# A change to a kernel

A Trainium2 kernel in raw Bass. Each change is traced through the code before it is run; then its result is given, and at the end why.

## The inputs

From the reference program:

~~~python
D_MODEL = 1024
BATCH = 1
SEQ = 512
DEPTH = 2
GRID_W = 64
CTX_LEN = 256
N_MIXERS = 2
N_FNET_LAYERS = (DEPTH + 1) // 2
N_RWKV_LAYERS = DEPTH // 2
N_VRES_LAYERS = N_RWKV_LAYERS - 1
FNET_GROUPS = 4
FNET_GROUP_DIM = D_MODEL // FNET_GROUPS
HEAD_SIZE = 64
N_HEADS = D_MODEL // HEAD_SIZE
D_DECAY_LORA = 64
D_AAA_LORA = 64
D_MV_LORA = 32
D_GATE_LORA = 128
N_DIRS = 2
N_EXPERTS = 16
D_EXPERT = 1024
CAPACITY_FACTOR = 2
NORM_EPS = 1e-6
LNX_EPS = 64e-5
HEAD_DIM = 64
N_GROUP_HEADS = 4
GROUP_WIDTH = N_GROUP_HEADS * HEAD_DIM
MIX_WIDTH = 4 * GROUP_WIDTH
MLA_Q_RANK = 256
MLA_KV_RANK = 128
MLA_NOPE = 64
MLA_ROPE = 32
MLA_V = 64
SWA_KV_HEADS = 2
SWA_WINDOW = 128
IDX_HEADS = 8
IDX_DIM = 32
DSA_TOPK = 256
FOX_HEADS = 4
D_FF = 4 * D_MODEL
ROPE_THETA = 10000.0
Q_BLOCK = 128
EPS = 1e-6
IN_WIDTH = sum(IN_SPLITS)
_drawn_inputs = setup_inputs
def setup_inputs(seed=0):
    out = dict(first_inputs(seed))
    for name, value in second_inputs(seed + 1).items():
        if name != "x":
            out[name + "_2"] = value
    return out
def setup_inputs(seed=0):
    import zlib
    import numpy as np
    out = dict(_drawn_inputs(seed))
    spreads = {}
    factors = {'ada_b': 3.033,
     'fnet_bo': 7.535,
     'rw_w1': 3.38,
     'rw_w2': 3.361,
     'rw_lnx_b': 8.0,
     'mla_q_norm_2': 8.0,
     'mla_kv_norm_2': 5.794,
     'swa_sinks_2': 8.0,
     'fox_b_f_2': 3.88}
    for name, (base, spread) in spreads.items():
        noise = np.random.default_rng([zlib.crc32(name.encode()), seed]).standard_normal(out[name].shape)
        drawn = base * np.exp(spread * noise) if base else spread * noise
        out[name] = __import__('jax').numpy.asarray(drawn.astype(out[name].dtype))
    for name, factor in factors.items():
        out[name] = (out[name] * factor).astype(out[name].dtype)
    return out
~~~

## The kernel

This version passes the check below. Parts that the changes do not touch are left out, as marked.

~~~python
import concourse.bass as bass
from concourse import mybir
from contextlib import ExitStack, contextmanager
import itertools
import math
import numpy as np
D = 1024
KT = D // 128
NX, NC = 512, 256
NE = 16
CAPX, CAPC = 2 * NX // NE, 2 * NC // NE
FILL = CAPX + CAPC
# ... lines 13 to 18 left out
CH, GC = 64, 4
NCH, NCX = (NX + NC) // CH, NX // CH
# ... lines 21 to 52 left out
assert _n <= 4096
PER = {
    "expert_ctx": dict(slab=12, fed=1),
    "expert": dict(slab=6, more=6, fed=1),
    "layer": dict(slab=24, filled=8, fed=0, asked=1, answered=0, nd=32, na=18, np=2),
    "ada": dict(slab=3, filled=3, fed=0, asked=0, answered=0),
}
RK_PE, RK_DVE, RK_ACT, RK_POOL = [], [], [], []
LV_DVE, LV_ACT, LV_POOL = [], [], []
EARLY = (4, 5)
for _d in range(2):
    _a = 1 - _d
    _z = [("z", _a, _j) for _j in range(1, 12)]
    _zs = lambda n: [_z.pop(0) for _ in range(min(n, len(_z)))]
    RK_PE += [("vt", 0), ("vt", 1)] if _d == 0 else []
    RK_PE += [("x0", _d, 0), ("pre", _a, 0), ("pre", _a, 1), ("x0", _d, 1), ("x0", _d, 2)] + _zs(1)
    RK_PE += [("mv", _d, 0)] + _zs(1) + [("mv", _d, 1)] + _zs(1) + [("mv", _d, 2)] + _zs(1)
    RK_PE += [("kn", 0)] * _d + _zs(_d) + [("kn", 1), ("var",)] * _d
    for _l in range(1, 6):
        _n = _l in (1, 5)
        RK_PE += [("T", _d, _l, 0), ("T", _d, _l, 1)] + _zs(_n) + [("T", _d, _l, 2), ("XX", _d, _l, 0)] + _zs(_n)
        RK_PE += [("XX", _d, _l, 1)] + _zs(_l == 5) + [("XX", _d, _l, 2)] + _zs(_n)
    RK_PE += [("gate",), ("bonus",)] * _d
    assert not _z
    RK_PE += [("sb", _a, 0), ("sk", _a, 0), ("wu", _d, 0), ("ba", _a, 0), ("kt", _a, 0), ("sb", _a, 1), ("sk", _a, 1)]
    RK_PE += [("wu", _d, 1), ("wu", _d, 2)] + ([] if _d else [("mean",)]) + [("ba", _a, 1), ("kt", _a, 1)]
    RK_PE += [("ar", _d, 0), ("kv", _d, 0), ("sb", _a, 2), ("sk", _a, 2), ("bc", _d, 0), ("ar", _d, 1), ("kv", _d, 1)]
    RK_PE += [("ba", _a, 2), ("kt", _a, 2), ("bc", _d, 1), ("y", _d, 1), ("kv", _d, 2), ("ar", _d, 2), ("bc", _d, 2), ("y", _d, 2)]
    RK_DVE += [("pp",)] if _d else []
# ... lines 82 to 89 stand in the diff
    RK_DVE += [("mt", _a, 1)] + ([] if _d else [("cen",)]) + [("ar", _d, 0), ("mt", _a, 2), ("bc", _d, 0)]
    RK_DVE += [("ar", _d, 1), ("bc", _d, 1), ("y", _d, 1), ("ar", _d, 2), ("bc", _d, 2), ("y", _d, 2), ("zi", _d)]
    RK_ACT += [] if _d else [("vt", 0), ("vt", 1)]
    RK_ACT += [("pw", _a), ("pa", _a), ("pwc", _a), ("pac", _a)] + [("kq",)] * _d
    RK_ACT += [("mv", _d, _b) for _b in range(3)] + [("kn", 0), ("kn", 1), ("var",)] * _d
# ... lines 95 to 101 stand in the diff
RK_BANK = {"vt": (0, 1), "x0": (2, 3, 2), "mv": (0, 1, 0), "kn": (1, 4), "var": (5,), "T": (2, 3, 2), "gate": (5,), "bonus": (6,), "mean": (6,),
           "sb": (4, 4, 4), "sk": (5, 5, 5), "ba": (0, 0, 0), "kt": (1, 1, 1), "wu": (2, 3, 2), "ar": (6, 6, 5)}
RK_READ = {}
for _name in RK_PE:
    _k, _rest = _name[0], _name[1:]
    if _k == "pre":
        RK_READ[_name] = {(6, 4)[_rest[1]]: [("act", (("pw", "pwc")[_rest[1]], _rest[0]))],
                          (7, 5)[_rest[1]]: [("act", (("pa", "pac")[_rest[1]], _rest[0]))]}
    elif _k == "XX":
        _pair = 4 * (_rest[2] % 2)
        RK_READ[_name] = {_pair: [("lva", _name)], _pair + 1: [("lva", _name)]} if _rest[1] < 5 else {(0, 4, 1)[_rest[2]]: [("lva", _name)]}
    elif _k == "z":
        RK_READ[_name] = {6: [("dve", _name)]} if _rest[1] < 11 else {}
        if _rest[1] == GC:
            RK_READ[_name][7] = [("dve", ("yf", _rest[0]))]
    elif _k == "kv":
        RK_READ[_name] = {(7, 3, 7)[_rest[1]]: [("dve", ("bc",) + _rest)]}
        if _rest[1]:
            RK_READ[_name][(None, 2, 4)[_rest[1]]] = [("dve", ("y",) + _rest)]
    elif _k in ("bc", "y"):
        RK_READ[_name] = {}
    else:
        _by = {"sb": ("act", ("nt",) + _rest), "sk": ("dve", ("mt",) + _rest), "mean": ("dve", ("cen",)), "gate": ("dve", ("res",))}
        _by.update({_q: ("dve", _name) for _q in ("x0", "ar", "bonus")}, T=("lvd", _name))
        RK_READ[_name] = {RK_BANK[_k][_rest[-1] if _rest else 0]: [_by.get(_k, ("act", _name))]}
RK_FREE, _last = {}, {}
for _before in (1, 0):
    for _name in RK_PE:
        RK_FREE[_name] = {_b: [(_e, _s, _was - _before) for _e, _s in _steps] for _b in RK_READ[_name] if _b in _last
# ... lines 131 to 138 left out
ATTENTION = [(_v, _i) for _v in VARIANTS for _i in range(NX // 128)]
# ... lines 140 to 159 left out
for _u in range(len(ATTENTION)):
    _more = _u + 1 < len(ATTENTION)
    AT_PE += [("T", _u, 0), ("T", _u, 1)] + [("L", _u + 1, 0), ("L", _u + 1, 1)] * _more + [("OT", _u - 1)] * (_u > 0)
    AT_PE += [("T", _u, 2), ("T", _u, 3)] + [("L", _u + 1, 2), ("L", _u + 1, 3)] * _more + [("A", _u)]
    AT_ACT += [("pt", _u, 0), ("pt", _u, 1)] + [("exp", _u + 1, 0), ("exp", _u + 1, 1)] * _more + [("ot", _u - 1)] * (_u > 0)
    AT_ACT += [("pt", _u, 2), ("pt", _u, 3)] + [("exp", _u + 1, 2), ("exp", _u + 1, 3)] * _more
    AT_DVE += [("red", _u + 1, _h) for _h in range(HEADS)] * _more + [("ev", _u)] + [("keep", 3)] * (_u == 3)
# ... lines 167 to 187 left out
    def next(self, *name):
        at = place_in(self.order, name)
        n, self.last = at - self.last, at
        assert n > 0, name
        return n
    def one(self, *name):
        n = self.next(*name)
        assert n == 1, name
        return n
# ... lines 197 to 241 left out
class Side:
# ... lines 243 to 250 left out
    def next(self, name):
        self.t[name].n += 1
        return self.t[name].at()
# ... lines 254 to 260 left out
    def next_bank(self):
        self.bank += 1
        return self.K.banks[(self.bank - 1) % self.width]
# ... lines 264 to 292 left out
def build(nc, slabs_d, vecs_d, tabs1_d, tabs2_d, aux_d, lora_d, x_d, ctx_d, out_d, kv_d):
# ... lines 294 to 298 left out
    with stack:
        def sb(name, shape):
# ... lines 301 to 303 left out
        ring = [sb(f"ring{s}", [128, KT, HALF]) for s in range(RING)]
        resx, resc = sb("resx", [128, KT, NX]), sb("resc", [128, KT, NC])
        hx, hc = sb("hx", [128, KT, NX]), sb("hc", [128, KT, NC])
        vecs, tabs1 = sb("vecs_sb", [128, NVEC]), sb("tabs1_sb", [128, NTAB1])
        mod = sb("mod", [128, 2, 6, KT, 2])
        mods = mod[:, :, :, :, :].rearrange("p l j k c -> p (l j k) c")
        cell = sb("cell", [1, 1])[:, :]
        tiny = sb("tiny", [128, 1])[:, :]
        work = sb("work", [128, WORK])
# ... lines 313 to 316 left out
        rk_pe, rk_dve, rk_act, rk_pool = (sem(n) for n in ("rk_pe", "rk_dve", "rk_act", "rk_pool"))
# ... lines 318 to 328 left out
        class K:
            wrong = set()
            banks = P
# ... lines 332 to 414 left out
        Rx, o = cut(work, 0, KT + 2, NX), (KT + 1) * NX
# ... lines 416 to 428 left out
        ktile, o = cut(work, o, 768), o + 768
# ... lines 430 to 436 left out
        ETs, o = cut(work, o, 4 * NCH), o + 4 * NCH
        diffs = [diff, cut(work, o - 4 * NCH - 2 * CH - 3 * NX, 768)]
        pp, o = cut(work, o, 10), o + 10
        lnx, o = cut(work, o, 2), o + 2
# ... lines 441 to 445 left out
        for names in (NT, MT, NT, MT):
            names.append(cut(work, o, NCH, CH))
            o += 768
        T = MT
        bd, o = cut(work, o, 768), o + 768
        kd, o = cut(work, o, 768), o + 768
# ... lines 452 to 454 left out
        Ex, o = cut(work, o, NX), o + NX
        XX, o = cut(work, o, 2, NCH, CH), o + 2 * 768
        NL, o = cut(work, o, NCH, CH), o + 768
        WU, o = cut(work, o, NCH, 2 * CH), o + 2 * 768
        Vt, o = cut(work, o, NCH, CH), o + 768
        kn, o = cut(work, o, 768), o + 768
        ksum, o = cut(work, o, NX), o + NX
        ksr, o = cut(work, o, NX), o + NX
# ... lines 463 to 465 left out
        lw65, Lx65, Rev65 = (z.rearrange("p (c n) -> p c n", c=NCH) for z in (lw, Lx, Rev))
# ... lines 467 to 470 left out
        for z in (hxf, ring_a):
            o = 0
            for names, *shape in ((BK, NCH, 2 * CH), (AM, NCH, 2 * CH), (QB, NCX, CH), (QK, NCX, CH)):
                names.append(cut(z, o, *shape))
                o += math.prod(shape)
        ar = [cut(ring_b, at, NCH, 2 * CH) for at in (0, 1536)]
        E3 = ring_b[:, 3072:3840]
        BA = [z[:, 0:2 * NCH * 2 * CH].rearrange("p (h c n) -> p h c n", h=2, c=NCH)[:, :, :, 0:CH] for z in (hxf, ring_a)]
        Z = [Zs[:, d * CH:(d + 1) * CH] for d in range(2)]
        ETd, ETa = ([ETs[:, (2 * q + d) * NCH:(2 * q + d + 1) * NCH] for d in range(2)] for q in range(2))
        At, Bc, Rt = [], [], []
        for z in (hcf, rcf):
            At.append(z[:, 0:768].rearrange("p (c n) -> p c n", c=NCH))
            Bc.append(z[:, 768:1536].rearrange("p (c n) -> p c n", c=NCH))
            Rt.append(z[:, 1536:2048].rearrange("p (c n) -> p c n", c=NCX))
# ... lines 486 to 497 left out
        S, o = cut(work, o, HEADS, NX), o + HEADS * NX
# ... lines 499 to 569 left out
        CHAIN = [tuple(range(NCH)), (3, 2, 1, 0) + tuple(range(NCH - 1, 3, -1))]
# ... lines 571 to 591 left out
        CHUNKED = "p (c n) -> p c n"
        def rk_done(engine, p, *name):
            order = {"pe": RK_PE, "dve": RK_DVE, "act": RK_ACT, "pool": RK_POOL}[engine]
            return {"pe": rk_pe, "dve": rk_dve, "act": rk_act, "pool": rk_pool}[engine], rk_count(order, p, name)
# ... lines 596 to 603 left out
        def _(sp):
# ... lines 605 to 617 left out
            def experts(l, first, apart):
                ahead = RING if l == 0 else 2 * RING
                others = {1: ("act", "g0"), 3: ("dve", "hid0"), 5: ("act", "g1"), 7: ("dve", "hid1"), 10: ("dve", "ys0"), 11: ("dve", "ys1")}
                def pair(i, last=False):
                    by_pe = 0
                    for q in range(12):
# ... lines 624 to 635 left out
                        elif not last or q < 9:
# ... lines 637 to 659 left out
            def load_keys(p):
                sp.dma_start(ktile, kv_d[0, p]).then_inc(k_loaded, 16)
# ... lines 662 to 669 left out
            with sp.Fori(0, KT) as p:
                sp.wait_ge(*rk_done("dve", p, "ksr"))
# ... lines 672 to 687 left out
        def _(pe):
# ... lines 689 to 1079 left out
            def banks(p, *name, after=()):
                front, back = isinstance(p, int) and p < 0, isinstance(p, int) and p == KT
                freed = [(engine, before) + step for steps in RK_FREE[name].values() for engine, step, before in steps
                         if not (front and (step[0] in ("bonus", "res", "mv") or engine == "act" and step in RK_ACT[:RK_ACT.index(("pw", 0))])) and not (back and step[0] != "z")]
                for engine in ("dve", "act", "pool"):
                    order = {"dve": RK_DVE, "act": RK_ACT, "pool": RK_POOL}[engine]
                    last = max(((-step[1], place_in(order, step[2:])) for step in list(after) + freed if step[0] == engine), default=None)
                    if last:
                        pe.wait_ge(*rk_done(engine, p + last[0], *order[last[1] - 1]))
                for engine, order in (("lvd", LV_DVE), ("lva", LV_ACT), ("lvp", LV_POOL)):
                    last = max(((-step[1], place_in(order, step[2:])) for step in list(after) + freed if step[0] == engine), default=None)
                    if last and p + last[0] >= 0:
                        pe.wait_ge(*lv_done(engine, p + last[0], *order[last[1] - 1]))
                pe.sem_inc(pe_steps)
                return [P[b] for b in RK_READ[name]]
            def chunks(b):
                return range(GC * b, GC * b + GC)
            def first_levels(p, d, *groups):
                for b in groups:
                    out, = banks(p, "x0", d, b, after=[("lvp", 0, "nl", d, b)])
# ... lines 1100 to 1102 left out
            def turned_values(p):
                pe.wait_ge(v_loaded, p * 16 + 16)
                for h, cc in enumerate((range(0, 8), range(8, NCH))):
                    out, = banks(p, "vt", h)
# ... lines 1107 to 1109 left out
            def lora_products(p, d):
                if d == 0:
                    pe.wait_ge(k_loaded, p * 32 + 64)
                for h, (at, n) in enumerate(((NC, NX), (0, NC))):
                    outw, outa = banks(p, "pre", d, h)
                    pe.matmul(outw[:, 0:n], wa2[two[d], 0:128], HW[two[d], at:at + n], start=True, stop=True)
                    pe.matmul(outa[:, 0:n], wa2[two[1 - d], 128:256], HA[two[1 - d], at:at + n], start=True, stop=True).then_inc(rk_pe, rk.next("pre", d, h))
            def key_sums(p, h):
                at, n = ((0, NC), (NC, NX))[h]
                out, = banks(p, "kn", h, after=[("act", 0, "kq")])
                mm(out[:, 0:n], headones, kn[:, at:at + n], 0, 1).then_inc(rk_pe, rk.next("kn", h))
            def head_sums(p, name, x, engine, step):
                out, = banks(p, name, after=[(engine, 0) + step])
                mm(out[:, :], headones, x, 0, 1).then_inc(rk_pe, rk.next(name))
            def gate_product(p):
                pe.wait_ge(g_loaded, p * 16 + 16)
                out, = banks(p, "gate", after=[("act", 0, "var")])
                mm(out[:, :], g2p, HG, 0, 1).then_inc(rk_pe, rk.next("gate"))
            def values_in(p, d, b):
                out, = banks(p, "mv", d, b, after=[("act", 0, "vt", 1), ("dve", 1 - d, "mt", d, b)])
# ... lines 1130 to 1144 left out
            def level_t(p, d, l, b):
                banks(p, "T", d, l, b, after=[("lva", 0, "XX", d, l - 1, b)] if l > 1 else [("lvp", 0, "ni", d, b), ("dve", 0, "x0", d, b)])
                level_products(d, l, b).then_inc(rk_pe, rk.one("T", d, l, b))
            def level_x(p, d, l, b):
                banks(p, "XX", d, l, b, after=[("lvd", 0, "T", d, l, b)])
                double_products(d, l, b).then_inc(rk_pe, rk.one("XX", d, l, b))
            def middle_levels(p, d):
                xx, ts = (lv_count(order, p, (name, d, 2, 0)) for order, name in ((LV_ACT, "XX"), (LV_DVE, "T")))
                with pe.Fori(0, 3) as i:
                    for b in range(3):
                        pe.wait_ge(lv_act, i * 3 + (xx - 3 + b))
                        if b == 2:
                            pe.wait_ge(lv_dve, i * 3 + ts)
                        pe.sem_inc(pe_steps)
                        level_products(d, 2, b).then_inc(rk_pe, 1)
                    for b in range(3):
                        pe.wait_ge(lv_dve, i * 3 + (ts + b))
                        if b == 2:
                            pe.wait_ge(lv_act, i * 3 + xx)
                        pe.sem_inc(pe_steps)
                        double_products(d, 2, b).then_inc(rk_pe, 1)
                for l in range(2, 5):
                    for name in ("T", "XX"):
                        for b in range(3):
                            rk.one(name, d, l, b)
            def chain(p, d, j):
                c = CHAIN[d][j]
                out = banks(p, "z", d, j, after=[("dve", d, "zi", d) if j == 1 else ("dve", 0, "z", d, j - 1)]
                             + [("dve", d, "yf", 1 - d)] * (j == GC))
                if c >= GC:
                    m = heads2(P[7][:, CH * (c - GC):CH * (c - GC + 1)], Z[d], Rt[d][:, c - GC, :])
                if j < NCH - 1:
                    m = heads2(out[0][:, 0:CH], At[d][:, c, :], Z[d])
# ... lines 1178 to 1184 stand in the diff
                    mk = heads2(outk[:, q * 128:q * 128 + n], kd[:, c * CH:(c + 1) * CH], ar[d][:, c, 0:n], across=True)
                mb.then_inc(rk_pe, rk.next("sb", d, b))
                mk.then_inc(rk_pe, rk.one("sk", d, b))
            def turned_keys(p, d, b):
                outb, = banks(p, "ba", d, b)
                outk, = banks(p, "kt", d, b)
                for q, c in enumerate(chunks(b)):
                    turn2(outb[:, q * CH:(q + 1) * CH], bd[:, c * CH:(c + 1) * CH])
                    mb = turn2(outb[:, 256 + q * CH:256 + (q + 1) * CH], ar[d][:, c, 0:CH])
                    mk = turn2(outk[:, q * CH:(q + 1) * CH], kd[:, c * CH:(c + 1) * CH], across=True)
                mb.then_inc(rk_pe, rk.next("ba", d, b))
                mk.then_inc(rk_pe, rk.one("kt", d, b))
            def inverse_times(p, d, b):
                out, = banks(p, "wu", d, b, after=[("lva", 0, "XX", d, 5, b), ("act", 0, "mv", d, b)])
                for q, c in enumerate(chunks(b)):
                    m = heads2(out[:, q * 128:(q + 1) * 128], XT[:, c, :], AM[d][:, c, :])
                m.then_inc(rk_pe, rk.one("wu", d, b))
            def other_term(outs, d, b, q, part):
                c = GC * b + q
                if part == 0:
                    return heads2(outs[0][:, q * CH:(q + 1) * CH], BK[d][:, c, CH:128], Vt[:, c, :], first=q == 0, last=False, across=True)
                return heads2(outs[1][:, q * CH:(q + 1) * CH], Vt[:, c, :], QK[d][:, c - GC, :], first=q == 0, last=False, across=True)
            def chunk_products(p, d, b, beside=None):
                out, = banks(p, "ar", d, b, after=[("act", 0, "wu", d, b)] + [("pool", 1 - d, "qm", d, b)] * (b > 0))
                if beside is not None:
                    others = banks(p, "kv", d, beside)
                for q, c in enumerate(chunks(b)):
                    m = heads2(out[:, q * 128:q * 128 + CH], WU[:, c, 0:CH], BK[d][:, c, 0:CH])
                    if beside is not None:
# ... lines 1214 to 1218 left out
                m.then_inc(rk_pe, rk.one("ar", d, b))
                if beside is not None:
                    mo.then_inc(rk_pe, rk.one("kv", d, beside))
            def chunk_sums(p, d, b, beside=None):
                outs = [P[n] for n in RK_READ["kv", d, b]]
                pe.wait_ge(*rk_done("pe", p, "kv", d, b))
                if beside is not None:
                    others = banks(p, "kv", d, beside)
# ... lines 1227 to 1248 left out
            for p in range(KT):
                for d in range(2):
# ... lines 1251 to 1290 left out
                    else:
                        gate_product(p)
                        head_sums(p, "bonus", ksr, "dve", ("ksr",))
# ... lines 1294 to 1313 left out
            for j in range(1, NCH):
# ... lines 1315 to 1321 left out
            dense_summed([(Rx[:, 1:KT + 1, :], NX)], [(sqx3, P[7], NX)], 2)
# ... lines 1323 to 1330 left out
            def at_ready(l, *name, after=()):
                for engine, order in (("dve", AT_DVE), ("act", AT_ACT)):
                    last = max((place_in(order, step[1:]) for step in list(after) + AT_FREE.get(name, []) if step[0] == engine), default=0)
# ... lines 1334 to 1340 left out
            with me.loop("layer", 2) as l:
# ... lines 1342 to 1351 left out
                def rotated(name):
                    out = at_ready(l, "rot", name, after=[("dve", "u", name)])
                    mm(out[:, :], tab2(f"rot{TURN[name][2]}"), sines[TURNED.index(name) % 3], 0, 1).then_inc(at_pe, ak.one("rot", name))
                def index_scores(i, half):
                    n = 128 * (i + 1)
                    for h in range(4 * half, 4 * half + 4):
                        out = at_ready(l, "ix", i, h, after=[("dve", "r", "cki")])
                        rows = slice(32 * (h % 4), 32 * (h % 4) + 32)
                        mm(out[:, 0:n], Fm[rows, 10 + h // 4, 128 * i:128 * i + 128], Fm[rows, 17, 0:n], 0, 1).then_inc(at_pe, ak.one("ix", i, h))
                def low_rank(j):
                    out = at_ready(l, "uq", j, after=[("dve", "nrm")])
# ... lines 1363 to 1368 left out
                def forgets(h):
                    out = at_ready(l, "fg", h, after=[("dve", "lf", 2)])
# ... lines 1371 to 1373 left out
                def logits(u, pair):
# ... lines 1375 to 1378 left out
                    for h in pair:
                        outs.append(at_ready(l, "L", u, h, after=[("dve", "keep", i)] * (v == "dsa" and i > 0)))
# ... lines 1381 to 1393 left out
                def turned(u, h):
                    v, i = ATTENTION[u]
                    k0, k1 = span(v, i)
                    out = at_ready(l, "T", u, h, after=[("act", "exp", u, h)])
# ... lines 1398 to 1400 left out
                def times_values(u, h):
# ... lines 1402 to 1404 left out
                    out = at_ready(l, "A", u, after=[("act", "pt", u, h)])
# ... lines 1406 to 1409 left out
                def turned_rows(u):
                    out = at_ready(l, "OT", u, after=[("dve", "ev", u)])
# ... lines 1412 to 1441 left out
                for j, tiles in enumerate(((0, 1), (2,))):
                    out = at_ready(l, "ss", j, after=[("act", "x", "ackv")])
# ... lines 1444 to 1469 left out
                for tt in range(4):
# ... lines 1471 to 1475 left out
                    elif tt == 1:
                        forgets(0)
                        forgets(1)
                    elif tt == 2:
# ... lines 1480 to 1498 left out
                at_ready(l, after=[("act", "x", "dk1"), ("dve", "r", "ck1")])
# ... lines 1500 to 1580 left out
        def _(act):
# ... lines 1582 to 1695 left out
            for what, half in WIDE:
                for b, m4, at, n in wide(what, half):
                    f = 4 * half + m4
                    dst = Rx[:, 1 + f, :] if what == "r" else {"k": Kst, "v": Vst}[what][:, f, at:at + n]
# ... lines 1700 to 1705 left out
            ONE = lambda z, n=GC: z.rearrange(CHUNKED, c=n)
            def copied(p, dst, src, *name):
                act.wait_ge(*rk_done("pe", p, *({"nt": "sb"}.get(name[0], name[0]),) + name[1:]))
                act.activation(dst, src, ACT.Copy).then_inc(rk_act, rk.next(*name))
            def turned_values(p):
                copied(p, Vt[:, 0:8, :], ONE(rk_bank("vt", 0)[:, :], 8), "vt", 0)
                copied(p, Vt[:, 8:NCH, :], ONE(rk_bank("vt", 1)[:, 0:256]), "vt", 1)
            def squared_keys(p):
                act.wait_ge(k_loaded, p * 32 + 64)
                act.activation(kn, ktile, ACT.Square, scale=pp[:, 4:5]).then_inc(rk_act, rk.next("kq"))
            def sigmoids(p, d):
                act.wait_ge(*(rk_done("dve", p, "pp") if d == 0 else rk_done("pool", p - 1, "kds", 0)))
                for h, (names, lo, hi) in enumerate(((("pw", "pa"), GC, NCH), (("pwc", "pac"), 0, GC))):
# ... lines 1719 to 1721 left out
                    act.activation(lw65[:, lo:hi, 1:65], bw[:, 0:n].rearrange(CHUNKED, c=hi - lo), ACT.Sigmoid, bias=pp[:, d:d + 1]).then_inc(rk_act, rk.next(names[0], d))
                    act.activation(bd[:, lo * CH:hi * CH], ba[:, 0:n], ACT.Sigmoid, bias=pp[:, 2 + d:3 + d]).then_inc(rk_act, rk.next(names[1], d))
            def key_factors(p, d):
                act.wait_ge(*rk_done("act", p, "pac", d))
                act.activation(kd, bd, ACT.Identity, bias=pp[:, 9:10], scale=pp[:, 5:6]).then_inc(rk_act, rk.next("ka", d))
# ... lines 1727 to 1729 left out
            def key_logs(p):
                logs(p, kn[:, 0:NC], rk_bank("kn", 0)[:, 0:NC], eps[:, 0:1], 1.0, "kn", 0)
                logs(p, kn[:, NC:768], rk_bank("kn", 1)[:, :], eps[:, 0:1], 1.0, "kn", 1)
            def key_roots(p):
                act.wait_ge(*rk_done("act", p, "kn", 1))
                act.activation(kn, kn, ACT.Exp, scale=-0.5).then_inc(rk_act, rk.next("kr"))
# ... lines 1736 to 1743 left out
            def affine(p):
                act.wait_ge(*rk_done("dve", p, "yn"))
                act.activation(Yc, Yc, ACT.Identity, bias=lnx[:, 1:2], scale=lnx[:, 0:1]).then_inc(rk_act, rk.next("aff"))
            def decays(p, d):
                act.wait_ge(*rk_done("dve", p, "scan", d))
                incl, excl = (Lx65[:, :, 1:65], Lx65[:, :, 0:64]) if d == 0 else (Rev65[:, :, 0:64], Rev65[:, :, 1:65])
                act.activation(lw65[:, :, 1:65], excl, ACT.Exp, scale=DECAY)
                act.activation(Ex.rearrange(CHUNKED, c=NCX), incl[:, GC:NCH, :], ACT.Exp, scale=DECAY)
                act.activation(ETa[d].unsqueeze(2), Lx65[:, :, 64:65], ACT.Exp, scale=DECAY)
                act.activation(E3.rearrange(CHUNKED, c=NCH), incl, ACT.Exp, scale=-DECAY).then_inc(rk_act, rk.next("exps", d))
            def score_copy(p, d, b):
                if b:
                    act.wait_ge(*rk_done("pe", p, "sb", d, b))
                    act.activation(QB[d][:, GC * b - GC:GC * b, :], ONE(rk_bank("sb", d, b)[:, :])[:, :, CH:128], ACT.Copy)
                copied(p, NT[d][:, GC * b:GC * b + GC, :], ONE(rk_bank("sb", d, b)[:, :])[:, :, 0:CH], "nt", d, b)
# ... lines 1759 to 1956 left out
        def _(v):
# ... lines 1958 to 2219 left out
            for turn, (what, half) in enumerate(WIDE):
                for k in range(KT):
# ... lines 2222 to 2225 left out
                    elif turn:
# ... lines 2227 to 2234 left out
            def r_of(slot):
                return Rx[:, bass.ds(slot, 1), :].rearrange("p a b -> p (a b)")
            def parameters(p):
# ... lines 2238 to 2240 left out
                v.drain()
                v.tensor_scalar(column(9), column(5), -1.0, 1.0, ALU.mult, ALU.add).then_inc(rk_dve, rk.next("pp"))
            def totals(p, d):
                v.wait_ge(*rk_done("act", p - 1 if d == 0 else p, "exps", d))
                v.tensor_copy(ETd[d], ETa[d]).then_inc(rk_dve, rk.one("et", d))
            def first_levels(p, d):
                for b in range(3):
                    v.wait_ge(*rk_done("pe", p, "x0", d, b))
                    v.tensor_tensor(X[:, GC * b:GC * b + GC, :], rk_bank("x0", d, b)[:, 0:256].rearrange(CHUNKED, c=GC),
                                    bc(eye2.unsqueeze(1), 128, GC, CH), ALU.add).then_inc(rk_dve, rk.one("x0", d, b))
            def level(p, d, l, b):
                v.wait_ge(*rk_done("pe", p, "T", d, l, b))
                v.tensor_tensor(T[d][:, GC * b:GC * b + GC, :], rk_bank("T", d, l, b)[:, 0:256].rearrange(CHUNKED, c=GC),
                                bc(levels[:, 1 - d, l, :].unsqueeze(1), 128, GC, CH), ALU.mult).then_inc(lv_dve, 1)
            def chain(p, d, j):
                v.wait_ge(*rk_done("pe", p, "z", d, j))
                if j < NCH - 1:
                    c = CHAIN[d][j]
                    v.scalar_tensor_tensor(Z[d], rk_bank("z", d, j)[:, 0:CH], ETd[d][:, c:c + 1], Bc[d][:, c, :], ALU.mult, ALU.add).then_inc(rk_dve, rk.next("z", d, j))
                else:
                    v.tensor_tensor(Y, Y, P[7][:, :], ALU.add).then_inc(rk_dve, rk.next("yf", d))
            def scan(p, d):
                v.wait_ge(*rk_done("act", p, "pac", d))
                m = v.tensor_tensor_scan(Lx, tab("chunk"), lw, 0.0, ALU.mult, ALU.add)
                if d == 1:
                    v.drain()
                    m = v.tensor_tensor(Rev65, bc(Lx65[:, :, 64:65], 128, NCH, 65), Lx65, ALU.subtract)
                m.then_inc(rk_dve, rk.next("scan", d))
# ... lines 2269 to 2291 stand in the diff
                incl_d = bc(tab("incl")[:, d * CH:(d + 1) * CH].unsqueeze(1), 128, GC, CH)
                v.wait_ge(*rk_done("pe", p, "sk", d, b))
                p3 = rk_bank("sk", d, b)[:, :].rearrange(CHUNKED, c=GC)
                if b:
                    v.tensor_tensor(QK[d][:, xb, :], p3[:, :, CH:128], incl_d, ALU.mult)
                v.tensor_tensor(MT[d][:, cs_, :], p3[:, :, 0:CH], bc(tab("strict")[:, d * CH:(d + 1) * CH].unsqueeze(1), 128, GC, CH), ALU.mult).then_inc(rk_dve, rk.next("mt", d, b))
            def centred(p):
                v.wait_ge(*rk_done("pe", p, "mean"))
                v.scalar_tensor_tensor(Yc, rk_bank("mean")[:, :], -1.0 / CH, Y, ALU.mult, ALU.add).then_inc(rk_dve, rk.next("cen"))
            def normed(p):
                v.wait_ge(*rk_done("act", p, "rs"))
                v.tensor_tensor(Yc, Yc, sqs, ALU.mult).then_inc(rk_dve, rk.next("yn"))
            def with_bonus(p):
                v.wait_ge(*rk_done("act", p, "aff"))
                v.tensor_tensor(Yc, Yc, bonus, ALU.add).then_inc(rk_dve, rk.next("res1"))
            def gated(p):
                v.wait_ge(*rk_done("pe", p, "gate"))
                v.wait_ge(*rk_done("dve", p, "res1"))
                v.tensor_tensor(r_of(p), Yc, rk_bank("gate")[:, :], ALU.mult).then_inc(rk_dve, rk.next("res"))
            def bonuses(p):
                v.wait_ge(*rk_done("pe", p, "bonus"))
                v.tensor_tensor(bonus, rk_bank("bonus")[:, :], vtile[:, NC:768], ALU.mult).then_inc(rk_dve, rk.one("bonus"))
            def transitions(p, d, b):
                cs_, xb = slice(GC * b, GC * b + GC), slice(GC * b - GC, GC * b)
                v.wait_ge(*rk_done("pe", p, "ar", d, b))
                p3 = rk_bank("ar", d, b)[:, :].rearrange(CHUNKED, c=GC)
                if b:
                    v.tensor_tensor(Rt[d][:, xb, :], p3[:, :, CH:128], ar[d][:, cs_, CH:128], ALU.add)
                v.tensor_tensor(At[d][:, cs_, :], p3[:, :, 0:CH], bc(eye2.unsqueeze(1), 128, GC, CH), ALU.add).then_inc(rk_dve, rk.one("ar", d, b))
            def additions(p, d, b):
                cs_ = slice(GC * b, GC * b + GC)
                v.wait_ge(*rk_done("pe", p, "bc", d, b))
                p3 = rk_bank("kv", d, b)[:, 0:256].rearrange(CHUNKED, c=GC)
                v.tensor_tensor(Bc[d][:, cs_, :], p3, bc(ETd[d][:, cs_].unsqueeze(2), 128, GC, CH), ALU.mult).then_inc(rk_dve, rk.one("bc", d, b))
                if b:
                    v.wait_ge(*rk_done("pe", p, "y", d, b))
                    p2 = P[list(RK_READ["kv", d, b])[1]][:, 0:256]
                    y = Y[:, 256 * (b - 1):256 * b]
                    if d == 0:
                        v.tensor_copy(y, p2).then_inc(rk_dve, rk.one("y", d, b))
                    else:
                        v.tensor_tensor(y, y, p2, ALU.add).then_inc(rk_dve, rk.one("y", d, b))
            def first_state(p, d):
                v.wait_ge(*rk_done("dve", p, "bc", d, 2))
                v.tensor_copy(Z[d], Bc[d][:, CHAIN[d][0], :]).then_inc(rk_dve, rk.one("zi", d))
            v.wait_ge(k_loaded, 32)
            for z in (Y, Rx[:, 0, :], lnx, lnxn, pp, bonus, lw, Yc, sqs, Zs, ETs):
                v.memset(z, 0.0)
            v.memset(eps[:, 0:1], 1e-12)
            v.memset(eps[:, 1:2], 64e-5)
            v.drain()
# ... lines 2343 to 2352 stand in the diff
            for p in range(KT):
                for d in range(2):
                    a = 1 - d
                    if d == 1:
                        parameters(p)
                    totals(p, d)
                    first_levels(p, d)
                    for j in range(1, EARLY[d] + 1):
                        chain(p, a, j)
                    steps = iter(range(EARLY[d] + 1, NCH))
                    for l in range(1, 6):
                        level(p, d, l, 0)
                        level(p, d, l, 1)
                        if l in (1, 5):
                            chain(p, a, next(steps))
                        level(p, d, l, 2)
                        if l in (1, 5):
# ... lines 2370 to 2377 stand in the diff
                            chain(p, a, next(steps))
                        if l == 5 and d == 0:
# ... lines 2380 to 2391 stand in the diff
                                v.tensor_copy(lnx, lnxn).then_inc(rk_dve, rk.one("lnx"))
                            else:
                                weighted_keys(p)
                    if d == 1:
                        gated(p)
                        bonuses(p)
                    masked_scores(p, a, 0)
                    masked_scores(p, a, 1)
                    if d == 0:
                        centred(p)
                    transitions(p, d, 0)
                    masked_scores(p, a, 2)
                    additions(p, d, 0)
                    for b in (1, 2):
                        transitions(p, d, b)
                        additions(p, d, b)
                    first_state(p, d)
                assert rk.rest() == 0
            for j in range(1, NCH):
                chain(KT, 1, j)
            centred(KT)
            normed(KT)
            with_bonus(KT)
            gated(KT)
            v.wait_ge(*rk_done("pool", KT - 1, "qm", 0, 2))
            v.drain().then_inc(slab_used, 2)
            me.first_bank()
            me.width = 7
# ... lines 2420 to 2628 left out
        def _(pool):
# ... lines 2630 to 2652 left out
                    if k > 1:
                        pool.drain()
                    pool.wait_ge(norm_act, me.t["na"].at(k + 1))
                    for sq in parts:
                        m = pool.tensor_tensor(sq[:, 0, :], sq[:, 0, :], sq[:, k, :], ALU.add)
                return m
            me.t["na"].n = 1 + 2 * KT
            squares_summed(range(1, KT - 1), [sqx, sqc]).then_inc(squares_added, 1)
            pool.wait_ge(rows_stored, 96)
            with pool.Fori(0, NE // 2) as i:
                pool.wait_ge(index_ready, i + 1)
                pool.sem_inc(pool_steps)
                pool.indirect_dma_start(rowsx, None, rows_d, bass.IndirectOffsetOnAxis(index[:, 0:1], 0)).then_inc(gathered, 16)
                pool.indirect_dma_start(rowsc, None, rows_d, bass.IndirectOffsetOnAxis(index[0:2 * CAPC, 1:2], 0)).then_inc(gathered, 16)
            def late_biases(first, n, j):
                rows, m = mods[:, first:first + n, :], mod[:, 1, 3 * j + 1, :, :]
                gain = norm_g[:, 1, j, :].unsqueeze(2).to_broadcast([128, KT, 2])
                pool.tensor_tensor(rows, rows, vec("ada_b")[:, first:first + n].unsqueeze(2).to_broadcast([128, n, 2]), ALU.add)
                pool.drain()
                pool.tensor_tensor(m, m, gain, ALU.mult)
                pool.drain()
                pool.tensor_tensor(m, m, gain, ALU.add).then_inc(late_ready, 1)
            pool.wait_ge(late_placed, 2)
            late_biases(48, 24, 0)
            pool.wait_ge(late_placed, 4)
            late_biases(72, 24, 1)
            rk = Steps(RK_POOL)
            def masked_scores(p, d, b):
                xb = slice(GC * b - GC, GC * b)
# ... lines 2682 to 2695 stand in the diff
            for p in range(KT):
                for d in range(2):
                    before = p - 1 if d == 0 else p
                    for b in range(3):
                        cs_ = slice(GC * b, GC * b + GC)
                        pool.wait_ge(*rk_done("act", before, "wu", 1 - d, b))
                        pool.wait_ge(*rk_done("act", before, "nt", d, b))
                        pool.tensor_tensor(NL[:, cs_, :], NT[d][:, cs_, :], levels[:, d, 0, :].unsqueeze(1).to_broadcast([128, GC, CH]), ALU.mult)
                        pool.drain()
                        pool.tensor_tensor(XT[:, cs_, :], NL[:, cs_, :], eye2.unsqueeze(1).to_broadcast([128, GC, CH]), ALU.add).then_inc(lv_pool, 1)
                    for b in range(3):
                        cs_ = slice(GC * b, GC * b + GC)
                        pool.tensor_tensor(NT[d][:, cs_, :], NT[d][:, cs_, :], tab("strict")[:, d * CH:(d + 1) * CH].unsqueeze(1).to_broadcast([128, GC, CH]), ALU.mult)
                    pool.drain()
# ... lines 2710 to 2717 stand in the diff
            me.t["na"].n = 3 * (1 + 2 * KT)
            squares_summed(range(1, KT - 1), [sqx3]).then_inc(squares_added, 1)
            me.t["slab"].n = SLABS - 2 * LAYER_SLABS - NE * EXPERT_SLABS // 2
            me.t["na"].n += 2 * (1 + 2 * KT)
            with me.loop("layer", 2) as l:
                me.t["slab"].n += 8
                me.t["na"].n += 1
                squares_summed(range(1, KT - 1), [sq2]).then_inc(squares_added, 1)
                me.t["na"].n += KT + 1
                def sums(a, s1, s2, s3, s4):
                    pool.tensor_tensor(s3, a["a11"], a["a21"], ALU.subtract).then_inc(ff_pool, 1)
                    pool.tensor_tensor(s1, a["a21"], a["a22"], ALU.add).then_inc(ff_pool, 1)
                    pool.drain()
                    pool.tensor_tensor(s2, s1, a["a11"], ALU.subtract).then_inc(ff_pool, 1)
                    pool.drain()
                    pool.tensor_tensor(s4, a["a12"], s2, ALU.subtract).then_inc(ff_pool, 1)
                for c in range(2):
                    for sl in range(4):
                        pool.wait_ge(slab_loaded[me.slot()], me.landed())
                        w = me.next_slab()
                        for q in range(2):
                            n = 12 * c + 2 * sl + q
                            if n < 2:
                                pool.wait_ge(ff_turned, l * 4 + 1)
                            else:
                                pool.wait_ge(ff_pe, l * FF + (n - 1 if sl else 12 * c))
                            sums(up_weights(w, q), *(z[q] for z in sum_up))
                    for j in range(4):
                        n = 12 * c + 8 + j
# ... lines 2747 to 2926 left out
~~~

## The check

Each version is built for the chip and then run in the instruction-level simulator with its race detector on. The run must end, and the outputs must be finite and agree with the reference within bounds. A version can fail by a data race, a semaphore race, a deadlock, NaN or inf, wrong values, a read of memory that it has not written, or a refusal by the build. The simulator fills memory that was never written with NaN and refuses most reads of bytes that still belong to an earlier tile. The race detector takes semaphore waits and drains, with what follows from them, as order. Queue order serves between TensorE's matmuls and transposes, except in the row-tile case below; on another engine it does not order a compute instruction's write after an earlier compute instruction's read, whatever the distance. It also counts as data races, when nothing orders them, two engines on one PSUM bank and 32-partition quadrant, reads included; two matmuls from different row tiles of one tiling mode into one bank and quadrant; and two Pool instructions in which different Q7 cores both read or both write the same 16 partitions, the cores being counted from each operand's start partition. A wait on an engine's compute instruction covers its earlier compute instructions. Most reads of SBUF or PSUM bytes last written under another tensor's name are refused, padding included.

## Change 1, to the kernel above

~~~diff
--- before.py
+++ after.py
@@ -82,8 +82,7 @@
     _z = [("z", _a, _j) for _j in range(1, 11)] + [("yf", _a)]
     RK_DVE += [("et", _d)] + [("x0", _d, _b) for _b in range(3)] + _zs(EARLY[_d])
     for _l in range(1, 6):
-        _more = {1: [[("scan", _a)], [("kkn",)] * _d], 2: [[("kdk", _a), ("bdk", _a)], [("ksm", _a)] + [("yn",)] * _d],
-                 3: [[("ara", _a)], [("arr", _a)]], 4: [[], [("res1",), ("lnx",)] if _d else [("ksr",)]], 5: [[], []]}[_l]
+        _more = {1: [[("scan", _a)], [("kkn",)] * _d], 2: [[("yn",)] * _d, []], 3: [[("ara", _a)], []], 4: [[], [("res1",), ("lnx",)] if _d else [("ksr",)]], 5: [[], []]}[_l]
         RK_DVE += _zs(_l in (1, 5)) + _zs(_l in (1, 5)) + _more[0] + _zs(_l in (1, 5)) + _more[1] + _zs(_l == 5)
     assert not _z
     RK_DVE += [("res",), ("bonus",)] * _d + [("mt", _a, 0)]
@@ -95,7 +94,7 @@
     RK_ACT += [("ka", _a)] + [("kr",), ("rs",)] * _d + [("exps", _a)] + [("aff",)] * _d
     RK_ACT += [("nt", _a, 0), ("wu", _d, 0), ("ba", _a, 0), ("kt", _a, 0), ("nt", _a, 1), ("wu", _d, 1), ("wu", _d, 2)]
     RK_ACT += [("ba", _a, 1), ("kt", _a, 1)] + ([] if _d else [("sq",)]) + [("nt", _a, 2), ("ba", _a, 2), ("kt", _a, 2)]
-    RK_POOL += [("bds", _a), ("kds", _a), ("qm", _a, 1), ("qm", _a, 2)]
+    RK_POOL += [("kdk", _a), ("bdk", _a), ("ksm", _a), ("bds", _a), ("kds", _a), ("arr", _a), ("qm", _a, 1), ("qm", _a, 2)]
     LV_DVE += [("T", _d, _l, _b) for _l in range(1, 6) for _b in range(3)]
     LV_ACT += [("XX", _d, _l, _b) for _l in range(1, 6) for _b in range(3)]
     LV_POOL += [("nl", _d, _b) for _b in range(3)] + [("ni", _d, _b) for _b in range(3)]
@@ -1178,7 +1177,7 @@
                 m.then_inc(rk_pe, rk.next("z", d, j))
             def scores(p, d, b):
                 n = 2 * CH if b else CH
-                outb, = banks(p, "sb", d, b, after=[("pool", 0, "kds", d), ("dve", 0, "arr", d)])
+                outb, = banks(p, "sb", d, b, after=[("pool", 0, "arr", d), ("dve", 0, "ara", d)])
                 outk, = banks(p, "sk", d, b)
                 for q, c in enumerate(chunks(b)):
                     mb = heads2(outb[:, q * 128:q * 128 + n], bd[:, c * CH:(c + 1) * CH], ar[d][:, c, 0:n])
@@ -2269,23 +2268,11 @@
             def normed_keys(p):
                 v.wait_ge(*rk_done("act", p, "kr"))
                 v.scalar_tensor_tensor(kn, ktile, column(4), kn, ALU.mult, ALU.mult).then_inc(rk_dve, rk.next("kkn"))
-            def raw_keys(p, d):
-                v.wait_ge(*rk_done("act", p, "ka", d))
-                v.tensor_tensor(kd, kd, ktile, ALU.mult).then_inc(rk_dve, rk.next("kdk", d))
-                v.wait_ge(*rk_done("dve", p if d == 0 else p - 1, "kkn"))
-                v.tensor_tensor(bd, bd, kn, ALU.mult).then_inc(rk_dve, rk.one("bdk", d))
-            def keys_summed(p, d):
-                v.wait_ge(*rk_done("dve", p, "kdk", d))
-                if d == 0:
-                    v.tensor_copy(ksum, kd[:, NC:768]).then_inc(rk_dve, rk.next("ksm", d))
-                else:
-                    v.tensor_tensor(ksum, ksum, kd[:, NC:768], ALU.add).then_inc(rk_dve, rk.next("ksm", d))
             def decayed_sums(p, d):
                 v.wait_ge(*rk_done("act", p, "exps", d))
                 v.scalar_tensor_tensor(ar[d][:, :, 0:CH], kn.rearrange(CHUNKED, c=NCH), -1.0, lw65[:, :, 1:65], ALU.mult, ALU.mult).then_inc(rk_dve, rk.next("ara", d))
-            def decayed_queries(p, d):
-                v.tensor_tensor(ar[d][:, GC:NCH, CH:128], r_of(p + 2 if d == 0 else p + 1).rearrange(CHUNKED, c=NCX), Ex.rearrange(CHUNKED, c=NCX), ALU.mult).then_inc(rk_dve, rk.next("arr", d))
             def weighted_keys(p):
+                v.wait_ge(*rk_done("pool", p, "ksm", 1))
                 v.scalar_tensor_tensor(ksr, ksum, column(6), r_of(p + 1), ALU.mult, ALU.mult).then_inc(rk_dve, rk.one("ksr"))
             def masked_scores(p, d, b):
                 cs_, xb = slice(GC * b, GC * b + GC), slice(GC * b - GC, GC * b)
@@ -2343,10 +2330,7 @@
             parameters(-1)
             scan(-1, 0)
             normed_keys(-1)
-            raw_keys(-1, 0)
-            keys_summed(-1, 0)
             decayed_sums(-1, 0)
-            decayed_queries(-1, 0)
             for b in range(3):
                 masked_scores(-1, 0, b)
             v.drain().then_inc(rk_dve, rk.rest())
@@ -2370,8 +2354,8 @@
                             chain(p, a, next(steps))
                         if l == 1:
                             scan(p, a)
-                        elif l == 2:
-                            raw_keys(p, a)
+                        elif l == 2 and d == 1:
+                            normed(p)
                         elif l == 3:
                             decayed_sums(p, a)
                         if l in (1, 5):
@@ -2380,12 +2364,6 @@
                             chain(p, a, next(steps))
                         if l == 1 and d == 1:
                             normed_keys(p)
-                        elif l == 2:
-                            keys_summed(p, a)
-                            if d == 1:
-                                normed(p)
-                        elif l == 3:
-                            decayed_queries(p, a)
                         elif l == 4:
                             if d == 1:
                                 with_bonus(p)
@@ -2682,14 +2660,29 @@
                 pool.wait_ge(*rk_done("act", p, "nt", d, b))
                 pool.tensor_tensor(QB[d][:, xb, :], QB[d][:, xb, :], tab("incl")[:, d * CH:(d + 1) * CH].unsqueeze(1).to_broadcast([128, GC, CH]),
                                    ALU.mult).then_inc(rk_pool, rk.next("qm", d, b))
-            def decayed_bs(p, d):
-                pool.wait_ge(*rk_done("dve", p, "ksm", d))
+            def raw_keys(p, d):
+                pool.wait_ge(*rk_done("act", p, "ka", d))
+                pool.tensor_tensor(kd, kd, ktile, ALU.mult).then_inc(rk_pool, rk.next("kdk", d))
+                pool.wait_ge(*rk_done("dve", p if d == 0 else p - 1, "kkn"))
+                pool.tensor_tensor(bd, bd, kn, ALU.mult).then_inc(rk_pool, rk.one("bdk", d))
+            def keys_summed(p, d):
+                pool.wait_ge(*rk_done("pool", p, "kdk", d))
+                if d == 0:
+                    pool.tensor_copy(ksum, kd[:, NC:768]).then_inc(rk_pool, rk.one("ksm", d))
+                else:
+                    pool.tensor_tensor(ksum, ksum, kd[:, NC:768], ALU.add).then_inc(rk_pool, rk.one("ksm", d))
+            def decayed_keys(p, d):
                 pool.wait_ge(*rk_done("act", p, "exps", d))
-                pool.tensor_tensor(bd, bd, E3, ALU.mult).then_inc(rk_pool, rk.next("bds", d))
-            def decayed_keys(p, d):
-                pool.tensor_tensor(kd, kd, E3, ALU.mult).then_inc(rk_pool, rk.next("kds", d))
-            decayed_bs(-1, 0)
+                pool.wait_ge(*rk_done("pool", p, "ksm", d))
+                pool.tensor_tensor(bd, bd, E3, ALU.mult).then_inc(rk_pool, rk.one("bds", d))
+                pool.tensor_tensor(kd, kd, E3, ALU.mult).then_inc(rk_pool, rk.one("kds", d))
+            def decayed_queries(p, d):
+                r = Rx[:, p + 2 if d == 0 else p + 1, :]
+                pool.tensor_tensor(ar[d][:, GC:NCH, CH:128], r.rearrange(CHUNKED, c=NCX), Ex.rearrange(CHUNKED, c=NCX), ALU.mult).then_inc(rk_pool, rk.one("arr", d))
+            raw_keys(-1, 0)
+            keys_summed(-1, 0)
             decayed_keys(-1, 0)
+            decayed_queries(-1, 0)
             masked_scores(-1, 0, 1)
             masked_scores(-1, 0, 2)
             assert rk.rest() == 0
@@ -2710,8 +2703,10 @@
                     for b in range(3):
                         cs_ = slice(GC * b, GC * b + GC)
                         pool.tensor_tensor(NT[d][:, cs_, :], NT[d][:, cs_, :], eye2.unsqueeze(1).to_broadcast([128, GC, CH]), ALU.add).then_inc(lv_pool, 1)
-                    decayed_bs(p, 1 - d)
+                    raw_keys(p, 1 - d)
+                    keys_summed(p, 1 - d)
                     decayed_keys(p, 1 - d)
+                    decayed_queries(p, 1 - d)
                     masked_scores(p, 1 - d, 1)
                     masked_scores(p, 1 - d, 2)
                 assert rk.rest() == 0
~~~

### Trace

1. The diff in order:
   - RK_DVE drops `kdk`, `bdk`, `ksm` and `arr`, and `yn` moves to the first place of level 2.
   - RK_POOL becomes kdk, bdk, ksm, bds, kds, arr, qm 1, qm 2 per half.
   - PE `scores` waits for pool `arr` and dve `ara` instead of pool `kds` and dve `arr`.
   - The DVE functions for kd, bd, ksum and the query half of ar go. `weighted_keys` gains a wait on pool `ksm`.
   - The DVE prologue and level loop lose those calls.
   - Pool gains `raw_keys`, `keys_summed`, `decayed_queries` and a merged `decayed_keys`, in the prologue and in the loop.

2. Do the order lists match the issue order? On DVE, d=0 runs scan at level 1, nothing at 2, `ara` at 3, `ksr` at 4. For d=1 it runs scan, `kkn`, `yn`, `ara`, then `res1`, `lnx`. The lists say the same. On Pool the prologue's `rk.next("kdk", 0)` steps over the 8 places of the first half, an increment of 9. Then `one` for bdk, ksm, bds, kds, arr (places 10 to 14), and qm at 15 and 16, so `rk.rest() == 0` holds. In the loop, p=0 d=0 gives places 1 to 8 and d=1 gives 9 to 16. Every `one` is adjacent to its predecessor.

3. Legality: all new Pool operands (kd, ktile, bd, kn, ksum, E3, Ex, Rx, ar) are SBUF on 128 partitions. No PSUM is touched, which the Trainium skill forbids to GpSimd. All start at the same partition, so core k keeps its own 16 partitions.

4. Read after write inside Pool. `bdk` touches bd, not kd. `ksm` reads kd after `pool.wait_ge(*rk_done("pool", p, "kdk", d))`. `bds` and `kds` follow a wait on `ksm`, which covers kdk and bdk too, and orders the write of kd after the read by `ksm`. The d=1 `ksm` adds onto the d=0 `ksum`. Its wait on kdk(p,1) is a later count than ksm(p-1,0), so it covers it.

5. Inputs from other engines. Does ktile have landed data for Pool? `raw_keys` waits on act `ka`. For the a=0 half, RK_ACT puts `kq` before `ka`, and `squared_keys` waits on `k_loaded`, so the load is ordered. For the a=1 half the same load was covered one half earlier. kn is covered by the wait on `kkn`, at p for d=0 and p-1 for d=1, the same head. `decayed_queries` has no wait of its own, but Pool has already waited for act `exps`, which writes Ex, in `decayed_keys`.

6. Reload of ktile and kn: does anything let the load of the next keys pass the Pool reads? The load side has `sp.wait_ge(*rk_done("dve", p, "ksr"))`, formerly behind kdk by DVE order. Now `weighted_keys` waits `rk_done("pool", p, "ksm", 1)`, after kdk(p,1) and bdk(p,1). So `ksr` carries both reads. The ACT Square into kn waits for that load's `k_loaded`, hence also follows bdk(p,1). The new wait closes it.

7. ksum: ksm(p,0) overwrites what `ksr` of p read. Pool waits `ka`, ACT `pac` for d=0 follows dve `pp` of p, and `pp` heads the second half of RK_DVE, after `ksr`. Ordered.

8. Ex and E3: the next `decays` overwrites Ex, which Pool `arr` now reads. `sigmoids` for d=1 waits only on pool `kds` 0, and `arr` comes after `kds`. Is the read of Ex exposed? PE `scores` now waits for pool `arr`. The next half's `pre` follows `sb` in RK_PE, and matmuls complete in order. The sigmoids read the `pre` banks (their wait stands in lines 1719 to 1721, left out), DVE `scan` waits `pac`, and `decays` waits `scan`. The chain arr, sb, pre, pac, scan, exps holds. E3 closes by the same chain since kds precedes arr.

9. ar: `arr` writes columns 64 to 127 while DVE `ara` writes 0 to 63, which are disjoint. Old readers of ar[d] are PE `sb`, `sk`, `ba` and DVE `transitions`. Pool's wait on exps(d) follows `scan` of that direction, which is later in RK_DVE than the previous transitions of d and later than `pre` on PE. PE readers wait for both `arr` and `ara`. lw, read by `ara`, is rewritten by sigmoids only after `pre`, which follows that `sb`.

10. Rx: `arr` reads slot p+2 for d=0 and p+1 for d=1. `gated(p)` writes slot p, last read on Pool by arr(p-1,1). DVE waited on PE `sk` after that. First trip p=-1 reads slot 1, written by ACT before exps(-1).
   Last trip p=7 reads slot 9 of `cut(work, 0, KT + 2, NX)`, in bounds, but `o = (KT + 1) * NX` makes slot 9 alias the next buffer. Which one it is stands in lines 416 to 428, left out. The old DVE read happened at level 3. The new Pool read is ordered before PE `sb` and DVE `mt`, so writers after `mt` are safe. A DVE write between level 3 and `mt`, such as `yf` into Y, would be exposed if the aliased buffer were Y. No printed line settles that.

11. Deadlock: DVE `ksr` at level 4 of d=0 waits on Pool ksm(p,1), which needs act `ka` and the earlier `kkn`. `ka` needs `pac`, with no need of `ksr`. The Pool work ahead of it waits on act `wu` and `nt` of the previous half. `kds` needs `exps`, which needs `scan` at level 1. PE `sb` waits for `arr` after the levels. `yn` waits `rs`, which ACT issues right after `kr`, already needed by `kkn`. No cycle appears.

12. Tail: `rk_done("pool", KT - 1, "qm", 0, 2)` is still the last Pool step, so it covers the new ones. In the prologue the write to ring_b by `arr` follows exps(-1), which writes the same ring through E3.

13. Weighing: the printed counts, orders and overwrites close. The riskiest new access is the Pool read of Ex, closed by `("pool", 0, "arr", d)` in `scores`. The residue is the slot 9 alias at p=7, which would be a data race if its buffer is written by DVE in levels 4 or 5. The forecast is that the version passes.

Verdict before the run: it passes the check (chance of passing: 73 in 100).

### Result

The version failed with a data race.

~~~text
RaceCondition: Single-core race (core 0)
READ(work) without proper synchronization with prior op WRITE(work) which is DVE instruction #857, but this READ is only synchronized with DVE instructions through #856.
Prior Instruction I-22901 : DVE TensorScalarPtr out=[dt.float32@work_set+18724:[[25344, 128], [1, 768]]] in=[dt.float32@work_set+21248:[[25344, 128], [1, 768]], dt.float32@work_set+24884:[[25344, 128], [1, 1]], dt.float32@work_set+18724:[[25344, 128], [1, 768]]] op0=AluOpType.mult reverse0=False op1=AluOpType.mult reverse1=False apply_transpose=False is_tensor_scalar_addr=False is_scalar_tensor_tensor=True is_tensor_tensor_scan=False negate_second_output=False  update:S[rk_dve]+=2
Current Instruction I-22903 : DVE TensorScalarPtr out=[dt.float32@ring0_set:[[4096, 128], [128, 12], [1, 64]]] in=[dt.float32@work_set+18724:[[25344, 128], [1, 768]], -1, dt.float32@work_set+11265:[[25344, 128], [65, 12], [1, 64]]] op0=AluOpType.mult reverse0=False op1=AluOpType.mult reverse1=False apply_transpose=False is_tensor_scalar_addr=False is_scalar_tensor_tensor=True is_tensor_tensor_scan=False negate_second_output=False  update:S[rk_dve]+=2
~~~

## Trying a fix

The prior instruction is `normed_keys`: it writes kn at work+18724 from ktile and kn. The current one is the `decayed_sums` product, which reads kn there and lw65 at 11265. Both are DVE instructions, and queue order does not make the written kn safe to read. The deleted DVE `raw_keys` held `v.wait_ge(*rk_done("dve", p if d == 0 else p - 1, "kkn"))`, which covered `ara` as well. The change moved that wait to Pool, and `exps` follows `scan`, not `kkn`. The wait must return before `ara`, for the head's own `kkn`; in `decayed_sums` it serves prologue and loop. Step 10's alias is mended too, as a precaution: at p=7 Pool reads slot 9, which aliases the next buffer. That pass has no head left, so slot 8 serves.

~~~diff
--- before.py
+++ after.py
@@ -2270,4 +2270,5 @@
                 v.scalar_tensor_tensor(kn, ktile, column(4), kn, ALU.mult, ALU.mult).then_inc(rk_dve, rk.next("kkn"))
             def decayed_sums(p, d):
+                v.wait_ge(*rk_done("dve", p if d == 0 else p - 1, "kkn"))
                 v.wait_ge(*rk_done("act", p, "exps", d))
                 v.scalar_tensor_tensor(ar[d][:, :, 0:CH], kn.rearrange(CHUNKED, c=NCH), -1.0, lw65[:, :, 1:65], ALU.mult, ALU.mult).then_inc(rk_dve, rk.next("ara", d))
@@ -2678,5 +2679,5 @@
                 pool.tensor_tensor(kd, kd, E3, ALU.mult).then_inc(rk_pool, rk.one("kds", d))
             def decayed_queries(p, d):
-                r = Rx[:, p + 2 if d == 0 else p + 1, :]
+                r = Rx[:, min(p + 2, KT) if d == 0 else p + 1, :]
                 pool.tensor_tensor(ar[d][:, GC:NCH, CH:128], r.rearrange(CHUNKED, c=NCX), Ex.rearrange(CHUNKED, c=NCX), ALU.mult).then_inc(rk_pool, rk.one("arr", d))
             raw_keys(-1, 0)
~~~

The restored wait puts `kkn` before every `ara`, and `kkn` is always issued earlier on DVE, so no deadlock follows and no increment or order list changes. Slot 8 holds finite values and is not written until the tail's `gated(KT)`, after Pool's last step. The other DVE pairs that leaned on the deleted waits are covered by waits on PE, ACT or Pool. What remains is a second race through a left-out line, so passing is likely. Chance of passing: 83 in 100.

The patched version passed the check.

The run confirms the wait on `kkn` as a cure; the patched version was not run on a chip. The slot 8 hunk rests on a guess at left-out lines, and no run tested it alone. The forecast's "after Pool's last step" is not shown: the wait on `qm` follows `gated(KT)`. DVE's wait on `sk` does order that write after Pool's `arr`.

## Why change 1 failed

The message turns on one rule: on the Vector queue, unlike between most TensorE instructions, queue order alone does not order a read after an earlier write by the same engine. Before the change, the Vector queue waited for its own write in `raw_keys(-1, 0)`. In the head loop, levels 2 and 3 lie between, and the DVE–PE round trip over `lv_dve` covers `kkn`, so only the prologue was exposed.

The Trainium skill, on VectorE, likewise says that the pipeline drain does not make a same-engine read-after-write safe. Its measured cases differ in shape, and the `exps` wait falls between, so harm on a chip is unclear (not run).

The trace in hindsight. No step visited the `kn` read in `decayed_sums`. Step 5's "kn is covered by the wait on `kkn`" holds for Pool's read, but that wait now belongs to Pool's `raw_keys` and does not order `ara` on DVE. Step 9 took `ara` as a writer of `ar` columns 0 to 63 and as a reader of lw, and never asked about its operand `kn`. Step 1 recorded that the DVE functions go, but no step listed the waits that went with them and asked which remaining DVE instruction had relied on each.

The printed code showed it: in the prologue, walked apart from the loop, no wait on `kkn` stands between `normed_keys(-1)` and the product in `decayed_sums(-1, 0)`.

Step 13's "The printed counts, orders and overwrites close" is false, since the order from `kkn` to the prologue's `ara` was open in printed code. It placed the residual risk at the alias of slot 9, which the message does not concern. The patched version redirects that read to slot 8, so its pass does not settle whether the alias was a fault.

To carry over. When work moves to another engine, list each wait in the removed block and check which later instruction on the old engine relied on it, including a wait by that engine on its own earlier write. Check the prologue separately, since loop work that orders the pair may be missing there.
